# A change to a kernel

A Trainium2 kernel in Tile for eight cores. Each change is traced through the code before it is run; then its result is given, and at the end why.

## The inputs

From the reference program:

~~~python
D_MODEL = 1024
BATCH = 1
SEQ = 2048
DEPTH = 1
GRID_W = 64
D_MIX = 1024
EPS = 1e-6
HG_HEADS = 4
HG_DK = 128
HG_DV = 128
HG_KW = HG_HEADS * HG_DK
HG_VW = HG_HEADS * HG_DV
CHUNK = 64
ATT_HEADS = 8
ATT_KV_HEADS = 2
ATT_DH = 64
ATT_GROUP = ATT_HEADS // ATT_KV_HEADS
ATT_QW = ATT_HEADS * ATT_DH
ATT_KVW = ATT_KV_HEADS * ATT_DH
ROPE_THETA = 10000.0
Q_BLOCK = 128
D_IN = 2 * HG_KW + HG_KW + 2 * HG_VW + ATT_QW + 2 * ATT_KVW
D_FF = -(-8 * D_MODEL // (3 * 256)) * 256
kernel_name = "hybrid_hgrn2_axial_gqa_encoder"
_drawn_inputs = setup_float32
def setup_float32(seed: int = 0) -> dict:
    key = jax.random.key(0)
    ks = jax.random.split(key, 16)
    f32 = jnp.float32
    gain = lambda k, shape: 1.0 + 0.02 * jax.random.normal(k, shape, f32)
    return {
        "x": jax.random.normal(ks[0], (BATCH, SEQ, D_MODEL), f32),
        "norm1_w": gain(ks[1], (DEPTH, D_MODEL)),
        "w_in": jax.random.normal(ks[2], (DEPTH, D_MODEL, D_IN), f32) * D_MODEL ** -0.5,
        "lb_logits": 0.5 * jax.random.normal(ks[3], (2, DEPTH + 1, HG_KW), f32),
        "hg_norm_w": gain(ks[4], (DEPTH, HG_DV)),
        "q_norm_w": gain(ks[5], (DEPTH, ATT_DH)),
        "k_norm_w": gain(ks[6], (DEPTH, ATT_DH)),
        "att_norm_w": gain(ks[7], (DEPTH, ATT_QW)),
        "w_out": jax.random.normal(ks[8], (DEPTH, D_MIX, D_MODEL), f32) * D_MIX ** -0.5,
        "norm2_w": gain(ks[9], (DEPTH, D_MODEL)),
        "w_gate_up": jax.random.normal(ks[10], (DEPTH, D_MODEL, 2 * D_FF), f32) * D_MODEL ** -0.5,
        "w_down": jax.random.normal(ks[11], (DEPTH, D_FF, D_MODEL), f32) * D_FF ** -0.5,
        "final_norm_w": gain(ks[12], (D_MODEL,)),
    }
def setup_float32(seed=0):
    import zlib
    import numpy as np
    out = dict(_drawn_inputs(seed))
    spreads = {}
    factors = {'lb_logits': 3.491,
     'hg_norm_w': 7.853,
     'q_norm_w': 4.456,
     'k_norm_w': 4.398,
     'att_norm_w': 4.717,
     'norm2_w': 4.733,
     'final_norm_w': 2.893}
    for name, (base, spread) in spreads.items():
        noise = np.random.default_rng([zlib.crc32(name.encode()), seed]).standard_normal(out[name].shape)
        drawn = base * np.exp(spread * noise) if base else spread * noise
        out[name] = jnp.asarray(drawn.astype(out[name].dtype))
    for name, factor in factors.items():
        out[name] = (out[name] * factor).astype(out[name].dtype)
    return out
def setup_inputs():
    return {k: jnp.asarray(v).astype(jnp.bfloat16) for k, v in setup_float32(0).items()}
~~~

## The kernel

This version passes the check below. Parts that the changes do not touch are left out, as marked.

~~~python
import numpy as np
import concourse.bass as bass
from concourse.libnrt import TRN2_NUM_CORES_PER_NODE, PhysicalAddress
from concourse.replica_groups import get_dma_mask_from_physical, logical_to_physical_core_id
from concourse import mybir
from concourse.kernels.custom_comms.mesh import tile_mesh_allgather_device, tile_mesh_alltoall_device
ACT = mybir.ActivationFunctionType
ALU = mybir.AluOpType
AX = mybir.AxisListType
F32 = mybir.dt.float32
BF = mybir.dt.bfloat16
U8 = mybir.dt.uint8
GROUPS = [list(range(8))]
ROW = ("core_a", "core_b", "hbm")
EPS = 1e-6
def input_shard_spec():
    return {"x": (None, ROW, None)}
def _rope_table():
    t = np.arange(2048)
    freqs = 10000.0 ** (-np.arange(0, 32, 2, dtype=np.float32) / np.float32(32))
    row = (t // 64).astype(np.float32)
    col = (t % 64).astype(np.float32)
    ang = np.concatenate([row[:, None] * freqs, col[:, None] * freqs], axis=-1).astype(np.float32)
    return np.concatenate([np.cos(ang), np.sin(ang)], axis=-1).astype(np.float32)
def _masks():
    s = np.arange(128)[:, None]
    t = np.arange(128)[None, :]
    return np.concatenate([s <= t, s >= t], axis=1).astype(np.uint8)
def kernel(tc, ins, outs):
# ... lines 30 to 40 left out
    V, S, G, T, D = nc.vector, nc.scalar, nc.gpsimd, nc.tensor, nc.sync
    def bc(ap, shape):
        return ap.to_broadcast(shape)
    from contextlib import ExitStack
    with ExitStack() as st:
        P = st.enter_context(tc.sbuf_pool(name="persist", bufs=1))
        W = st.enter_context(tc.sbuf_pool(name="wts", bufs=1))
        R = st.enter_context(tc.sbuf_pool(name="rot", bufs=2))
        PS = st.enter_context(tc.psum_pool(name="ps", bufs=2))
        eps_t = P.tile([128, 1], F32, name="eps_t")
        V.memset(eps_t[:], EPS)
        warm = P.tile([128, 1], F32, name="warm")
        S.activation(warm[:], eps_t[:], ACT.Tanh)
        x_sb = P.tile([128, 2, 1024], BF, name="x_sb")
        for t in range(2):
            D.dma_start(out=x_sb[:, t, :], in_=x_in[t * 128:(t + 1) * 128, :])
        n1b = P.tile([128, 1024], BF, name="n1b", tag="bw", bufs=1)
        D.dma_start(out=n1b[:], in_=ins["norm1_w"][0].partition_broadcast(128))
        ident = P.tile([128, 128], BF, name="ident")
        D.dma_start(out=ident[:], in_=ident_dram[:, :])
        prow = P.tile([64, 128], BF, name="prow")
# ... lines 62 to 64 left out
        wkv = W.tile([128, 8, 256], BF, name="wkv", **D2)
        D.dma_start(out=wkv[:], in_=w_in[:, :, 3072:3328])
        wsec = {}
        def load_sec(name, c0):
            w = W.tile([128, 8, 512], BF, name="w_" + name, **D1)
            D.dma_start(out=w[:], in_=w_in[:, :, c0:c0 + 512])
            wsec[name] = w
        qkw = P.tile([128, 2, 64], BF, name="qkw")
        D.dma_start(out=qkw[:, 0, :], in_=ins["q_norm_w"][0].partition_broadcast(128))
        D.dma_start(out=qkw[:, 1, :], in_=ins["k_norm_w"][0].partition_broadcast(128))
        rope = P.tile([128, 2, 64], F32, name="rope")
# ... lines 76 to 86 left out
        mask = P.tile([128, 2, 128], U8, name="mask")
        D.dma_start(out=mask[:], in_=mask_dram[:, :].rearrange("p (d t) -> p d t", d=2))
        vr = W.tile([128, 2, 1024], BF, name="vr", **D2)
        vi = vr[:, 0, :].rearrange("p (t f) -> p t f", t=2)
        rmask = vr[:, 1, :]
        mS = W.tile([128, 2, 2, 4, 128], BF, name="mS", **D2)
        ones = P.tile([128, 128], BF, name="ones")
        G.memset(ones[:], 1.0)
        nhalf = P.tile([128, 16], F32, name="nhalf")
# ... lines 96 to 98 left out
        G.memset(rmask.rearrange("p (c t) -> p c t", t=64)[:, :, 0:1], 0.0)
        def rstd_of(dst, ss, n, inv):
            G.tensor_scalar(out=dst, in0=ss, scalar1=inv, scalar2=EPS, op0=ALU.mult, op1=ALU.add)
            G.tensor_tensor(out=dst, in0=dst, in1=nhalf[:, 0:n], op=ALU.pow)
        hT = W.tile([128, 8, 256], BF, name="hT", **D2)
        for t in range(2):
            h = R.tile([128, 1024], BF, name="h", tag="hrow")
            ss = R.tile([128, 1], F32, name="ss1", tag="ss1")
            S.activation(h[:], x_sb[:, t, :], ACT.Square, accum_out=ss[:])
            rs = R.tile([128, 1], F32, name="rs1", tag="rs1")
# ... lines 109 to 111 left out
            hp = PS.tile([128, 8, 128], BF, name="hp", tag="mm")
# ... lines 113 to 116 left out
        qka = R.tile([128, 2, 64], F32, name="qka", tag="jb", bufs=1)
        V.scalar_tensor_tensor(out=qka[:], in0=qkw[:], scalar=-1.0, in1=qkw[:], op0=ALU.mult, op1=ALU.max)
        qkm = P.tile([128, 2], F32, name="qkm")
        V.tensor_reduce(out=qkm[:], in_=qka[:], op=ALU.max, axis=AX.X)
        shift = P.tile([128, 1], F32, name="shift")
        V.scalar_tensor_tensor(out=shift[:], in0=qkm[:, 0:1], scalar=-4.0, in1=qkm[:, 1:2], op0=ALU.mult, op1=ALU.mult)
        rt = P.tile([128, 2, 2, 4, 32], F32, name="rt")
# ... lines 124 to 130 left out
        def rope_norm(ps_ap, nh, t, qk, dst_view):
            sqx = W.tile([128, 2, 8, 64], F32, name="sqx", **D2)
            sq = sqx[:, 0]
            S.activation(sq[:, 0:nh, :], ps_ap, ACT.Square)
            ssq = R.tile([128, 8], F32, name="ssq", tag="ssq")
            V.tensor_reduce(out=ssq[:, 0:nh], in_=sq[:, 0:nh, :], op=ALU.add, axis=AX.X)
            rq = R.tile([128, 8], F32, name="rq", tag="rq")
# ... lines 138 to 141 left out
            tmp = W.tile([128, 4, 8, 32], F32, name="ropetmp", **D2)
            for kind, e in enumerate([0, 1, 0, 1]):
                eng = V if kind < 2 else G
                eng.tensor_tensor(out=tmp[:, kind, 0:nh, :], in0=xv[:, :, :, e],
                                  in1=bc(rt[:, t, qk, kind, :].unsqueeze(1), [128, nh, 32]), op=ALU.mult)
            V.tensor_tensor(out=dst_view[:, :, 0:32], in0=tmp[:, 0, 0:nh, :], in1=tmp[:, 1, 0:nh, :], op=ALU.subtract)
            G.tensor_tensor(out=dst_view[:, :, 32:64], in0=tmp[:, 2, 0:nh, :], in1=tmp[:, 3, 0:nh, :], op=ALU.add)
        kvp = P.tile([128, 772], BF, name="kvp")
        KV = P.tile([128, 8, 772], BF, name="KV")
        vview = kvp[:, 512:772].rearrange("p (t v d) -> p t v d", t=2, v=2)
        G.memset(vview[:, :, :, 64:65], 1.0)
        EG = mybir.EngineType
        man = ExitStack()
        man.enter_context(tc.manual_schedule(engines={EG.PE}))
        kv_ps = PS.tile([128, 2, 256], F32, name="kv_ps", tag="mm")
        for t in range(2):
            for k in range(8):
                T.matmul(kv_ps[:, t, :], lhsT=hT[:, k, t * 128:(t + 1) * 128], rhs=wkv[:, k, :], start=(k == 0), stop=(k == 7))
        def proj_T(name, use):
            for hh in range(2):
                ps = PS.tile([128, 2, 256], F32, name="pT_" + name, tag="st", bufs=4)
                for i in range(2):
                    h = hh * 2 + i
                    for k in range(8):
                        T.matmul(ps[:, i, :], lhsT=wsec[name][:, k, h * 128:(h + 1) * 128], rhs=hT[:, k, :],
                                 start=(k == 0), stop=(k == 7))
                use(slice(hh * 512, hh * 512 + 512), ps[:].rearrange("p h t -> p (h t)"))
        tg = W.tile([128, 2, 1024], F32, name="tg", **D1)
        gg = W.tile([128, 2, 1032], F32, name="gg", **D1)
        bb = W.tile([128, 2, 1024], F32, name="bb", **D1)
        EE = W.tile([128, 4, 1024], BF, name="EE", **D1)
        qk3 = W.tile([128, 4, 1024], BF, name="qk3", **D1)
        G.memset(gg[:, :, 0:8], 0.0)
        def silu_of(idx):
            svt = W.tile([128, 1024], F32, name="sv", **D2)
            def use(cs, ps):
                sv = svt[:, cs]
                with tc.issue_after(lns[-1].ins):
                    tanhs.append(S.activation(sv, ps, ACT.Tanh, scale=0.5))
                V.scalar_tensor_tensor(out=qk3[:, idx, cs], in0=sv, scalar=1.0, in1=ps, op0=ALU.add, op1=ALU.mult)
            return use
        last = []
        tanhs = []
        def gate_of(d):
            def use(cs, ps):
                last.append(S.activation(tg[:, d, cs], ps, ACT.Tanh, scale=0.5))
            return use
        q_ps = []
        for t in range(2):
            ps = PS.tile([128, 512], F32, name="q_ps", tag="pv")
# ... lines 192 to 195 left out
        for t in range(2):
            ps = kv_ps[:, t, :]
            S.copy(out=vview[:, t, :, 0:64], in_=ps[:, 128:256].rearrange("p (v d) -> p v d", v=2))
            kn = R.tile([128, 2, 64], F32, name="kn", tag="kn", bufs=1)
            rope_norm(ps[:, 0:128].rearrange("p (v d) -> p v d", v=2), 2, t, 1, kn[:])
            kz = R.tile([128, 2, 128], BF, name="kz", tag="kz")
# ... lines 202 to 208 left out
        for t in range(2):
            kT_ps = PS.tile([128, 2, 128], BF, name="kT_ps", tag="mm")
# ... lines 211 to 214 left out
        qz = {}
        qns = []
        for t in range(2):
            ps = q_ps[t]
            qn = W.tile([128, 8, 2, 64], BF, name="qn", **D2)
# ... lines 220 to 224 left out
        def q_T(t):
            for v in range(2):
                qT_ps = PS.tile([128, 4, 128], BF, name="qT_ps", tag="mm")
                for g in range(4):
                    T.transpose(qT_ps[:, g, :], qns[t][:, v * 4 + g, :, :].rearrange("p v d -> p (v d)"), ident[:])
                z = P.tile([128, 4, 128], BF, name=f"qz{t}{v}")
                S.copy(out=z[:], in_=qT_ps[:])
                qz[t, v] = z
        proj_T("fb", gate_of(1))
        pT_ps = PS.tile([128, 64], BF, name="pT_ps", tag="mm")
        T.transpose(pT_ps[:, 0:64], prow[0:64, :], ident[0:64, 0:64])
        pT = P.tile([128, 37], F32, name="pT")
        V.tensor_copy(out=pT[:], in_=pT_ps[:, 0:37])
        n2w = pT[:, 29:37]
        attw = pT[:, 8:12]
        hgw_half = P.tile([128, 1], F32, name="hgw_half")
        V.tensor_scalar(out=hgw_half[:], in0=pT[:, 12:13], scalar1=0.5, scalar2=None, op0=ALU.mult)
        lbv = pT[:, 13:29].rearrange("p (d l h) -> p d l h", d=2, l=2)
        lth = P.tile([128, 2, 4], F32, name="lth")
        V.tensor_tensor(out=lth[:], in0=lbv[:, :, 0, :], in1=lbv[:, :, 1, :], op=ALU.subtract)
        S.activation(lth[:], lth[:], ACT.Tanh, scale=0.5)
        Ac = P.tile([128, 2, 4], F32, name="Ac")
        Bc = P.tile([128, 2, 4], F32, name="Bc")
        nAc = P.tile([128, 2, 4], F32, name="nAc")
        V.tensor_scalar(out=Ac[:], in0=lth[:], scalar1=-0.25, scalar2=0.25, op0=ALU.mult, op1=ALU.add)
        V.tensor_scalar(out=Bc[:], in0=lth[:], scalar1=0.25, scalar2=0.75, op0=ALU.mult, op1=ALU.add)
        V.tensor_scalar(out=nAc[:], in0=lth[:], scalar1=0.25, scalar2=-0.25, op0=ALU.mult, op1=ALU.add)
# ... lines 252 to 260 left out
        qin = W.tile([128, 2, 1024], BF, name="qin", **D2)
        kin = W.tile([128, 2, 1024], BF, name="kin", **D2)
        qx = W.tile([128, 2, 1024], BF, name="qx", **D2)
        kE = W.tile([128, 2, 1024], BF, name="kE", **D2)
        kp = W.tile([128, 2, 1024], BF, name="kp", **D2)
        qs = W.tile([128, 2, 512], BF, name="qs", **D2)
        V.tensor_tensor_scan(out=bb[:, 0, :], data0=rmask, data1=gg[:, 0, 8:1032], initial=0.0, op0=ALU.mult, op1=ALU.add)
        V.tensor_tensor_scan(out=bb[:, 1, :], data0=gg[:, 1, 7:1031], data1=rmask, initial=0.0, op0=ALU.add, op1=ALU.mult)
        b4 = bb[:].rearrange("p d (h c t) -> p d h c t", h=4, c=4)
        g4 = gg[:, 1, 8:1032].rearrange("p (h c t) -> p h c t", h=4, c=4)
        ref = P.tile([128, 2, 4, 4], F32, name="ref")
        tot = P.tile([128, 2, 4, 4], F32, name="tot")
        dif = P.tile([128, 2, 4, 4], F32, name="dif")
        V.tensor_copy(out=ref[:, 0], in_=b4[:, 0, :, :, 31])
        V.tensor_copy(out=tot[:, 0], in_=b4[:, 0, :, :, 63])
        V.tensor_copy(out=ref[:, 1], in_=b4[:, 1, :, :, 32])
        V.tensor_tensor(out=tot[:, 1], in0=b4[:, 1, :, :, 63], in1=g4[:, :, :, 63], op=ALU.add)
# ... lines 278 to 282 left out
        V.tensor_tensor(out=dif[:], in0=tot[:], in1=ref[:], op=ALU.subtract)
        sca = P.tile([128, 2, 2, 4, 4], F32, name="sca")
        scb = P.tile([128, 2, 4, 6], F32, name="scb")
        V.memset(scb[:], 0.0)
        pairs = P.tile([128, 2, 4, 4], F32, name="pairs")
# ... lines 288 to 314 left out
        for t in range(2):
            ps = PS.tile([128, 512], F32, name="i_ps", tag="pv")
            for k in range(8):
                T.matmul(ps[:], lhsT=hT[:, k, t * 128:(t + 1) * 128], rhs=wsec["ui"][:, k, :], start=(k == 0), stop=(k == 7))
            S.copy(out=vi[:, t, :], in_=ps[:])
        man.close()
        def ck(ap):
            return ap.rearrange("p (hc t) -> p hc t", t=64)
        def per_chunk(ap):
            return bc(ap.rearrange("p h c -> p (h c)").unsqueeze(2), [128, 16, 64])
        kT = W.tile([128, 2, 2, 4, 128], BF, name="kT", **D2)
        for d in range(2):
            S.activation(EE[:, 2 * d, :], bb[:, d, :], ACT.Exp, scale=(1.0 if d == 0 else -1.0))
            V.tensor_tensor(out=kin[:, d, :], in0=qk3[:, 1 + d, :], in1=EE[:, 2 * d + 1, :], op=ALU.mult)
            V.tensor_tensor(out=ck(kE[:, d, :]), in0=ck(kin[:, d, :]), in1=per_chunk(sca[:, 0, d]), op=ALU.mult)
            for t in range(2):
                ps = PS.tile([128, 4, 128], BF, name="kinT", tag="pv")
                for h in range(4):
                    T.transpose(ps[:, h, :], kE[:, d, h * 256 + t * 128:h * 256 + (t + 1) * 128], ident[:])
                S.copy(out=kT[:, d, t], in_=ps[:])
        T0b = W.tile([128, 2, 4, 128], BF, name="T0b", **D2)
        snd = W.tile([128, 8, 66], F32, name="snd", **D2)
        rcx = W.tile([128, 10, 66], F32, name="rcx", **D2)
        snd4 = snd[:].bitcast(BF)[:, :, 0:128].rearrange("p (h f) (d v) -> p d h f v", f=2, d=2)
        sndd = snd[:, :, 64:66].rearrange("p (h f) d -> p d h f", f=2)
        for d in range(2):
            ct = []
            for t in (d, 1 - d):
                ps = PS.tile([128, 4, 128], F32, name="ctr", tag="pv")
                for h in range(4):
                    T.matmul(ps[:, h, :], lhsT=kT[:, d, t, h, :], rhs=vi[:, t, h * 128:(h + 1) * 128],
                             start=(h == 0), stop=True, skip_group_check=True)
                ct.append(ps)
            S.copy(out=T0b[:, d], in_=ct[0][:])
            cs = R.tile([128, 4, 128], F32, name="cs", tag="cs", bufs=1)
            V.tensor_tensor(out=cs[:], in0=T0b[:, d], in1=bc(scb[:, d, :, 4:5], [128, 4, 128]), op=ALU.mult)
            V.tensor_tensor(out=snd4[:, d], in0=ct[1][:].rearrange("p h (f v) -> p h f v", f=2),
                            in1=cs[:].rearrange("p h (f v) -> p h f v", f=2), op=ALU.add)
            V.tensor_copy(out=sndd[:, d], in_=bc(scb[:, d, :, 5:6], [128, 4, 2]))
        tile_mesh_alltoall_device(tc, rcx[:, 1:9, :], snd[:], replica_groups=GROUPS)
        for d in range(2):
# ... lines 356 to 359 left out
            for i in range(2):
                G.tensor_tensor(out=qs[:, d, :].rearrange("p (h i s) -> p h i s", i=2, s=64)[:, :, i, :], in0=qv_[:, :, t2, i, :],
                                in1=bc(scb[:, d, :, 2 + i:3 + i], [128, 4, 64]), op=ALU.mult)
            for t in range(2):
                ps = PS.tile([128, 4, 128], F32, name="sc_ps", tag="pv")
                for i, kk in ((fi, kin), (se, kp)):
                    for h in range(4):
                        T.matmul(ps[:, h, i * 64:i * 64 + 64], lhsT=kk[:, d, h * 256 + t * 128:h * 256 + (t + 1) * 128],
                                 rhs=qv_[:, h, t, i, :], start=True, stop=True)
                V.copy_predicated(out=mS[:, d, t], mask=bc(mask[:, d, :].unsqueeze(1), [128, 4, 128]), data=ps[:])
        oS = W.tile([128, 1024], F32, name="oS", **D2)
        for hp_ in range(2):
            oT = PS.tile([128, 2, 256], F32, name="oT", tag="pv")
            first = True
            for i in range(2):
                h = hp_ * 2 + i
                for d in range(2):
                    t2 = 1 - d
                    for t in range(2):
                        T.matmul(oT[:, i, t * 128:(t + 1) * 128], lhsT=vi[:, t, h * 128:(h + 1) * 128], rhs=mS[:, d, t, h, :],
                                 start=first, stop=False, skip_group_check=True)
                        first = False
                    T.matmul(oT[:, i, t2 * 128:t2 * 128 + 128], lhsT=T0b[:, d, h, :], rhs=qs[:, d, h * 128:(h + 1) * 128],
                             start=False, stop=(d == 1), skip_group_check=True)
            oSc = S.copy(out=oS[:, hp_ * 512:hp_ * 512 + 512], in_=oT[:].rearrange("p h t -> p (h t)"))
        for d in range(2):
            G.tensor_tensor(out=ck(qx[:, d, :]), in0=ck(qin[:, d, :]), in1=per_chunk(sca[:, 1, d]), op=ALU.mult)
        nms = {}
        def pass1(t):
            mx = R.tile([128, 2, 4, 4], F32, name="mx", tag="mx")
            for g in range(4):
                for j in range(4):
                    for v in range(2):
                        s1 = PS.tile([128, 512], F32, name="s1", tag="st", bufs=4)
                        T.matmul(s1[:], lhsT=qz[t, v][:, g, :], rhs=KV[:, 2 * j:2 * j + 2, v * 256:v * 256 + 256], start=True, stop=True)
                        V.tensor_reduce(out=mx[:, v, g, j:j + 1], in_=s1[:], op=ALU.max, axis=AX.X)
                    yield
            nm = R.tile([128, 2, 4], BF, name="nm", tag="nm")
            V.tensor_reduce(out=nm[:], in_=mx[:], op=ALU.max, axis=AX.X, negate=True)
            nms[t] = nm
        def rows(t):
            nm = nms[t]
            for v in range(2):
                mp = PS.tile([128, 4, 128], F32, name="mp", tag="pv")
                for g in range(4):
                    T.matmul(mp[:, g, :], lhsT=bc(nm[:, v, g:g + 1], [128, 128]), rhs=ident[:], start=True, stop=True)
                r = 64 if v == 0 else 0
                S.copy(out=qz[t, v][r:r + 1, :, :], in_=mp[r:r + 1, :, :])
        pvS = [P.tile([128, 2, 4, 65], F32, name=f"pvS{t}") for t in range(2)]
        def pass2(t, bias):
            pv = [PS.tile([128, 4, 65], F32, name="pv", tag="mm") for v in range(2)]
            pts = {}
            def scores(kt):
                s, hh = kt // 2, kt % 2
                for v in range(2):
                    sp = PS.tile([128, 512], F32, name="sT", tag="st", bufs=4)
                    T.matmul(sp[:], lhsT=KV[:, s, v * 256 + hh * 128:v * 256 + (hh + 1) * 128],
                             rhs=qz[t, v][:].rearrange("p g q -> p (g q)"), start=True, stop=True)
                    pt = R.tile([128, 4, 128], BF, name="pt", tag="pt", bufs=6)
                    S.activation(pt[:].rearrange("p g q -> p (g q)"), sp[:], ACT.Exp, bias=bias)
                    pts[kt, v] = pt
            def values(kt):
                s, hh = kt // 2, kt % 2
                for v in range(2):
                    for g in range(4):
                        T.matmul(pv[v][:, g, :], lhsT=pts[kt, v][:, g, :],
                                 rhs=KV[:, s, 512 + hh * 130 + v * 65:512 + hh * 130 + (v + 1) * 65],
                                 start=(kt == 0 and g == 0), stop=(kt == 15), skip_group_check=True)
            scores(0)
            yield
            for kt in range(1, 16):
                scores(kt)
                yield
                values(kt - 1)
            values(15)
            for v in range(2):
                V.tensor_copy(out=pvS[t][:, v], in_=pv[v][:])
        def unsafe():
            ok = R.tile([128, 2, 8], BF, name="ok", tag="ok", bufs=1)
            le = R.tile([128, 2, 8], BF, name="le", tag="le", bufs=1)
            for t in range(2):
                l = pvS[t][:].rearrange("p v g d -> p (v g) d")[:, :, 64]
                V.tensor_scalar(out=le[:, t], in0=l, scalar1=1e30, scalar2=None, op0=ALU.is_le)
                V.scalar_tensor_tensor(out=ok[:, t], in0=l, scalar=1e-30, in1=le[:, t], op0=ALU.is_ge, op1=ALU.mult)
            cnt = PS.tile([1, 16], F32, name="cnt", tag="pv")
            T.matmul(cnt[:], lhsT=ones[:, 0:1], rhs=ok[:].rearrange("p t h -> p (t h)"), start=True, stop=True)
            low = R.tile([1, 1], F32, name="low", tag="low", bufs=1)
            V.tensor_reduce(out=low[:], in_=cnt[:], op=ALU.min, axis=AX.X)
            flag = R.tile([1, 1], mybir.dt.int32, name="flag", tag="flag", bufs=1)
            V.tensor_scalar(out=flag[:], in0=low[:], scalar1=127.5, scalar2=None, op0=ALU.is_lt)
            return flag
        def att_out(t):
            pv = [pvS[t][:, v] for v in range(2)]
            rl = R.tile([128, 2, 4, 1], F32, name="rl", tag="rl")
            for v in range(2):
                V.reciprocal(out=rl[:, v], in_=pv[v][:, :, 64:65])
                V.tensor_tensor(out=pv[v][:, :, 0:64], in0=pv[v][:, :, 0:64], in1=bc(rl[:, v], [128, 4, 64]), op=ALU.mult)
            of = pvS[t][:].rearrange("p v g d -> p (v g) d")[:, :, 0:64]
            jk = R.tile([128, 512], BF, name="jk", tag="jb", bufs=1)
            ss = R.tile([128, 1], F32, name="ssa", tag="ssa")
            S.activation(jk[:].rearrange("p (h d) -> p h d", d=64), of, ACT.Square, accum_out=ss[:])
            rs = R.tile([128, 1], F32, name="rsa", tag="rsa")
            rstd_of(rs[:], ss[:], 1, 1.0 / 512)
            ob = R.tile([128, 512], BF, name="ob", tag="ob", bufs=1)
            V.tensor_scalar(out=ob[:].rearrange("p (h d) -> p h d", d=64), in0=of, scalar1=rs[:], scalar2=None, op0=ALU.mult)
            ps = PS.tile([128, 4, 128], BF, name="oTp", tag="pv")
            for j in range(4):
                T.transpose(ps[:, j, :], ob[:, j * 128:(j + 1) * 128], ident[:])
            V.tensor_tensor(out=mixT[:, t, 4:8, :], in0=ps[:], in1=bc(attw.unsqueeze(2), [128, 4, 128]), op=ALU.mult)
        def run(*streams):
            live = list(streams)
            while live:
                for g in list(live):
                    if next(g, live) is live:
                        live.remove(g)
        p2 = pass2(0, shift[:])
        for _ in range(8):
            next(p2)
        rcb = rcx[:].bitcast(BF)
        stb = W.tile([128, 8, 2, 64], BF, name="stb", **D2)
        st32 = W.tile([128, 2, 8, 64], F32, name="st32", **D2)
        man = ExitStack()
        man.enter_context(tc.manual_schedule(engines={EG.DVE, EG.PE, EG.Activation}))
        if True:
            V.memset(st32[:, 0, 0, :], 0.0)
            V.memset(st32[:, 1, 7, :], 0.0)
# ... lines 486 to 492 left out
        Sst = W.tile([128, 8, 2, 64], BF, name="Sst", **D2)
# ... lines 494 to 496 left out
        Sv = W.tile([128, 2, 4, 128], BF, name="Sv", **D2)
        mixT = P.tile([128, 2, 8, 128], BF, name="mixT")
        oF = W.tile([128, 1024], F32, name="oF", **D2)
        osq = W.tile([128, 1024], BF, name="osq", **D2)
        rn = W.tile([128, 1024], F32, name="rn", **D2)
        hgw_q = P.tile([128, 1], F32, name="hgw_q")
        V.tensor_scalar(out=hgw_q[:], in0=hgw_half[:], scalar1=0.5, scalar2=None, op0=ALU.mult)
        def hg_out():
            V.tensor_copy(out=Sv[:, 0].rearrange("p h (f v) -> p h f v", f=2),
                          in_=Sst[:, :, 0, :].rearrange("p (h f) v -> p h f v", f=2))
            G.tensor_copy(out=Sv[:, 1].rearrange("p h (f v) -> p h f v", f=2),
                          in_=Sst[:, :, 1, :].rearrange("p (h f) v -> p h f v", f=2))
            yield
            cs2 = [slice(0, 512), slice(512, 1024)]
            oX = [PS.tile([128, 2, 256], F32, name="oX", tag="pv") for _ in range(2)]
            for hp_ in range(2):
                for i in range(2):
                    h = hp_ * 2 + i
                    for d in range(2):
                        T.matmul(oX[hp_][:, i, :], lhsT=Sv[:, d, h], rhs=qx[:, d, h * 256:(h + 1) * 256], start=(d == 0), stop=(d == 1))
                yield
            for hp_ in range(2):
                V.tensor_tensor(out=oF[:, cs2[hp_]], in0=oX[hp_][:].rearrange("p h t -> p (h t)"), in1=oS[:, cs2[hp_]], op=ALU.add)
            yield
            for hp_ in range(2):
                S.activation(osq[:, cs2[hp_]], oF[:, cs2[hp_]], ACT.Square, scale=0.5)
            yield
            nrm = [PS.tile([128, 512], F32, name="nrm", tag="pv") for _ in range(2)]
            for hp_ in range(2):
                T.matmul(nrm[hp_][:], lhsT=ones[:], rhs=osq[:, cs2[hp_]], start=True, stop=True)
            yield
            for hp_ in range(2):
                S.activation(rn[:, cs2[hp_]], nrm[hp_][:], ACT.Ln, scale=1.0 / 128, bias=eps_t[:])
                yield
            for hp_ in range(2):
                S.activation(rn[:, cs2[hp_]], rn[:, cs2[hp_]], ACT.Exp, scale=-0.5)
            yield
            for hp_ in range(2):
                V.scalar_tensor_tensor(out=oF[:, cs2[hp_]], in0=oF[:, cs2[hp_]], scalar=hgw_q[:], in1=rn[:, cs2[hp_]], op0=ALU.mult, op1=ALU.mult)
                V.tensor_tensor(out=mixT[:, :, 2 * hp_:2 * hp_ + 2, :].rearrange("p t h s -> p h t s"),
                                in0=oF[:, cs2[hp_]].rearrange("p (h t s) -> p h t s", h=2, t=2),
                                in1=qk3[:, 3, cs2[hp_]].rearrange("p (h t s) -> p h t s", h=2, t=2), op=ALU.mult)
                yield
        fnw = P.tile([128, 1024], BF, name="fnw", tag="bw", bufs=1)
        D.dma_start(out=fnw[:], in_=ins["final_norm_w"][:].partition_broadcast(128))
        wo = []
        for half in range(2):
            w = W.tile([128, 8, 512], BF, name="wo", **D1)
            D.dma_start(out=w[:], in_=w_out[:, :, half * 512:(half + 1) * 512])
            wo.append(w)
        gu = {}
        def load_gu(c):
            w = W.tile([128, 8, 2, 256], BF, name="gu", **D1)
            for j in range(2):
                D.dma_start(out=w[:, :, j, :], in_=w_gu[:, :, j * 2816 + c * 256:j * 2816 + (c + 1) * 256])
            gu[c] = w
        for c in range(11):
            load_gu(c)
        x1 = {}
        h2T = {}
        h2rows = {}
        def outproj(t):
            x1t = P.tile([128, 1024], F32, name=f"x1_{t}")
            x1[t] = x1t
            for half in range(2):
                ps = PS.tile([128, 512], F32, name="op", tag="mm")
                for k in range(8):
                    T.matmul(ps[:], lhsT=mixT[:, t, k, :], rhs=wo[half][:, k, :], start=(k == 0), stop=(k == 7))
                V.tensor_tensor(out=x1t[:, half * 512:(half + 1) * 512], in0=ps[:], in1=x_sb[:, t, half * 512:(half + 1) * 512], op=ALU.add)
            h = R.tile([128, 1024], BF, name="h2", tag="hrow")
            ss = R.tile([128, 1], F32, name="ss2", tag="ss1")
            S.activation(h[:], x1t[:], ACT.Square, accum_out=ss[:])
            rs = R.tile([128, 1], F32, name="rs2", tag="rs1")
            rstd_of(rs[:], ss[:], 1, 1.0 / 1024)
            V.tensor_scalar(out=h[:], in0=x1t[:], scalar1=rs[:], scalar2=None, op0=ALU.mult)
            h2rows[t] = h
        def h2_T(t):
            h = h2rows[t]
            hp = PS.tile([128, 8, 128], BF, name="h2p", tag="mm")
            for k in range(8):
                T.transpose(hp[:, k, :], h[:, k * 128:(k + 1) * 128], ident[:])
            h2 = P.tile([128, 8, 128], BF, name=f"h2T_{t}")
            V.tensor_tensor(out=h2[:], in0=hp[:], in1=bc(n2w.unsqueeze(2), [128, 8, 128]), op=ALU.mult)
            h2T[t] = h2
        acts = {}
        fall = {}
        def gate_up(t):
            act = R.tile([128, 22, 128], BF, name="act", tag="act", bufs=1)
            for c in (range(11) if t == 0 else [2, 3, 4, 5, 6, 7, 8, 9, 10, 0, 1]):
                ps = PS.tile([128, 2, 2, 128], F32, name="gu_ps", tag="mm")
                for j in range(2):
                    for f in range(2):
                        for k in range(8):
                            T.matmul(ps[:, j, f, :], lhsT=gu[c][:, k, j, f * 128:(f + 1) * 128], rhs=h2T[t][:, k, :],
                                     start=(k == 0), stop=(k == 7))
                th = R.tile([128, 2, 128], F32, name="th", tag="th")
                S.activation(th[:], ps[:, 0], ACT.Tanh, scale=0.5)
                sg = R.tile([128, 2, 128], F32, name="sg", tag="sg")
                V.scalar_tensor_tensor(out=sg[:], in0=th[:], scalar=1.0, in1=ps[:, 0], op0=ALU.add, op1=ALU.mult)
                V.tensor_tensor(out=act[:, 2 * c:2 * c + 2, :], in0=sg[:], in1=ps[:, 1], op=ALU.mult)
            acts[t] = act
        def down(t, between=None):
            act = acts[t]
            x2 = x1[t]
            ss2 = R.tile([128, 2], F32, name="ssf", tag="ssf")
            for half in range(2):
                ps = PS.tile([128, 512], F32, name="dn_ps", tag="mm")
                for f in range(22):
                    T.matmul(ps[:], lhsT=act[:, f, :], rhs=dn[f // 2][:, f % 2, half * 512:(half + 1) * 512],
                             start=(f == 0), stop=(f == 21))
                if half == 0 and between:
                    between()
                hs = slice(half * 512, (half + 1) * 512)
                V.scalar_tensor_tensor(out=x2[:, hs], in0=ps[:], scalar=0.5, in1=x1[t][:, hs], op0=ALU.mult, op1=ALU.add)
                junk = R.tile([128, 512], BF, name="junk3", tag="jb", bufs=1)
                S.activation(junk[:], x2[:, hs], ACT.Square, accum_out=ss2[:, half:half + 1])
            fin = R.tile([128, 1024], BF, name="fin", tag="hrow")
            ov = out.rearrange("(r t p) f -> t p r f", t=2, p=128)
            fall[t] = [W.tile([128, 8, 512], BF, name="fall", **D1) for _ in range(2)]
            rs = R.tile([128, 1], F32, name="rs3", tag="rs1")
            ss = R.tile([128, 1], F32, name="ss3", tag="ss1")
            V.tensor_tensor(out=ss[:], in0=ss2[:, 0:1], in1=ss2[:, 1:2], op=ALU.add)
            rstd_of(rs[:], ss[:], 1, 1.0 / 1024)
            with tc.collective(replica_groups=GROUPS, shared_outs=[f[:] for f in fall[t]], sems=2) as cc:
                hs_ = [slice(half * 512, (half + 1) * 512) for half in range(2)]
                for half in range(2):
                    hs = hs_[half]
                    V.scalar_tensor_tensor(out=fin[:, hs], in0=x2[:, hs], scalar=rs[:], in1=fnw[:, hs], op0=ALU.mult, op1=ALU.mult)
                    if t == 0:
                        cc.remote_dma_broadcast_einops(fall[t][half][:], fin[:, hs], remote_sem=cc.sems[half], repeat="R p f -> S p R f")
                if t == 0:
                    for half in range(2):
                        cc.wait_inc(cc.sems[half], 16, acquire=[fall[t][half][:]])
                else:
                    for arm in tc.SwitchCoreId([mybir.EngineType.Pool, mybir.EngineType.SP], n=TRN2_NUM_CORES_PER_NODE):
                        rank = arm.logical % 8
                        chip = [PhysicalAddress.from_phys(logical_to_physical_core_id(arm.logical - rank + r, arm.node_id_4)) for r in range(8)]
                        masks = [get_dma_mask_from_physical(c.phys, chip[0].phys) for c in chip]
                        for half in range(2):
                            cc.remote_dma(fall[t][half][:, rank], fin[:, hs_[half]], remote_sem=cc.sems[half], pid=chip[0].pnc,
                                          routing_id=chip[0].rid, dma_engine_mask=masks[rank])
                        if rank == 0:
                            for half in range(2):
                                cc.wait_inc(cc.sems[half], sum(m.bit_count() for m in masks), acquire=[fall[t][half][:]])
                                D.dma_start(out=ov[t][:, :, hs_[half]], in_=fall[t][half][:])
            if t == 0:
                for half in range(2):
                    D.dma_start(out=ov[t][:, :, hs_[half]], in_=fall[t][half][:])
        hg = hg_out()
        run(p2)
        p2 = pass2(1, shift[:])
        for _ in range(4):
            next(p2)
        run(p2, hg)
        flag = unsafe()
        man.close()
        dn = []
        for c in range(11):
            w = W.tile([128, 2, 1024], BF, name="dn", **D2)
            D.dma_start(out=w[:], in_=w_dn[:, 2 * c:2 * c + 2, :])
            dn.append(w)
        engines = [EG.PE, EG.DVE, EG.Activation]
        redo = nc.values_load(flag[:], engines=engines, min_val=0, max_val=1)
        for arm in tc.Switch({e: redo for e in engines}, 2):
            if arm == 1:
                for t in range(2):
                    run(pass1(t))
                    rows(t)
                    run(pass2(t, 0.0))
        att_out(0)
        outproj(0)
        h2_T(0)
        att_out(1)
        gate_up(0)
        outproj(1)
        down(0, lambda: h2_T(1))
        load_gu(0)
        load_gu(1)
        gate_up(1)
        down(1)
def _bf_eye():
    import ml_dtypes
    return np.eye(128).astype(ml_dtypes.bfloat16)
~~~

## The check

Each version is built for the chip and then run in the instruction-level simulator with its race detector on. The run must end, and the outputs must be finite and agree with the reference within bounds. A version can fail by a data race, a semaphore race, a deadlock, NaN or inf, wrong values, a read of memory that it has not written, or a refusal by the build. The simulator fills memory that was never written with NaN and refuses most reads of bytes that still belong to an earlier tile. Tile gives a tile its slot at its first write; tiles of one tag take their slots in the order in which the code first writes them, while other ready work may be reordered; a deadlock over slots is found when the kernel is built. The race detector takes semaphore waits and drains, with what follows from them, as order. Queue order serves between TensorE's matmuls and transposes, except in the row-tile case below; on another engine it does not order a compute instruction's write after an earlier compute instruction's read, whatever the distance. It also counts as data races, when nothing orders them, two engines on one PSUM bank and 32-partition quadrant, reads included; two matmuls from different row tiles of one tiling mode into one bank and quadrant; and two Pool instructions in which different Q7 cores both read or both write the same 16 partitions, the cores being counted from each operand's start partition. A wait on an engine's compute instruction covers its earlier compute instructions. Most reads of SBUF or PSUM bytes last written under another tensor's name are refused, padding included.

## Change 1, to the kernel above

~~~diff
--- before.py
+++ after.py
@@ -158,14 +158,13 @@
             for k in range(8):
                 T.matmul(kv_ps[:, t, :], lhsT=hT[:, k, t * 128:(t + 1) * 128], rhs=wkv[:, k, :], start=(k == 0), stop=(k == 7))
         def proj_T(name, use):
-            for hh in range(2):
-                ps = PS.tile([128, 2, 256], F32, name="pT_" + name, tag="st", bufs=4)
-                for i in range(2):
-                    h = hh * 2 + i
-                    for k in range(8):
-                        T.matmul(ps[:, i, :], lhsT=wsec[name][:, k, h * 128:(h + 1) * 128], rhs=hT[:, k, :],
-                                 start=(k == 0), stop=(k == 7))
-                use(slice(hh * 512, hh * 512 + 512), ps[:].rearrange("p h t -> p (h t)"))
+            ps = PS.tile([128, 4, 256], F32, name="pT_" + name, tag="st")
+            for h in range(4):
+                for k in range(8):
+                    T.matmul(ps[:, h, :], lhsT=wsec[name][:, k, h * 128:(h + 1) * 128], rhs=hT[:, k, :],
+                             start=(k == 0), stop=(k == 7))
+                if h % 2:
+                    use(slice((h - 1) * 256, (h + 1) * 256), ps[:, h - 1:h + 1, :].rearrange("p h t -> p (h t)"))
         tg = W.tile([128, 2, 1024], F32, name="tg", **D1)
         gg = W.tile([128, 2, 1032], F32, name="gg", **D1)
         bb = W.tile([128, 2, 1024], F32, name="bb", **D1)
@@ -331,7 +330,7 @@
                 ps = PS.tile([128, 4, 128], BF, name="kinT", tag="pv")
                 for h in range(4):
                     T.transpose(ps[:, h, :], kE[:, d, h * 256 + t * 128:h * 256 + (t + 1) * 128], ident[:])
-                S.copy(out=kT[:, d, t], in_=ps[:])
+                (S.copy if d == 0 else V.tensor_copy)(out=kT[:, d, t], in_=ps[:])
         T0b = W.tile([128, 2, 4, 128], BF, name="T0b", **D2)
         snd = W.tile([128, 8, 66], F32, name="snd", **D2)
         rcx = W.tile([128, 10, 66], F32, name="rcx", **D2)
@@ -345,7 +344,7 @@
                     T.matmul(ps[:, h, :], lhsT=kT[:, d, t, h, :], rhs=vi[:, t, h * 128:(h + 1) * 128],
                              start=(h == 0), stop=True, skip_group_check=True)
                 ct.append(ps)
-            S.copy(out=T0b[:, d], in_=ct[0][:])
+            V.tensor_copy(out=T0b[:, d], in_=ct[0][:])
             cs = R.tile([128, 4, 128], F32, name="cs", tag="cs", bufs=1)
             V.tensor_tensor(out=cs[:], in0=T0b[:, d], in1=bc(scb[:, d, :, 4:5], [128, 4, 128]), op=ALU.mult)
             V.tensor_tensor(out=snd4[:, d], in0=ct[1][:].rearrange("p h (f v) -> p h f v", f=2),
@@ -381,7 +380,7 @@
                         first = False
                     T.matmul(oT[:, i, t2 * 128:t2 * 128 + 128], lhsT=T0b[:, d, h, :], rhs=qs[:, d, h * 128:(h + 1) * 128],
                              start=False, stop=(d == 1), skip_group_check=True)
-            oSc = S.copy(out=oS[:, hp_ * 512:hp_ * 512 + 512], in_=oT[:].rearrange("p h t -> p (h t)"))
+            V.tensor_copy(out=oS[:, hp_ * 512:hp_ * 512 + 512], in_=oT[:].rearrange("p h t -> p (h t)"))
         for d in range(2):
             G.tensor_tensor(out=ck(qx[:, d, :]), in0=ck(qin[:, d, :]), in1=per_chunk(sca[:, 1, d]), op=ALU.mult)
         nms = {}
@@ -389,10 +388,10 @@
             mx = R.tile([128, 2, 4, 4], F32, name="mx", tag="mx")
             for g in range(4):
                 for j in range(4):
+                    s1 = PS.tile([128, 2, 512], F32, name="s1", tag="st")
                     for v in range(2):
-                        s1 = PS.tile([128, 512], F32, name="s1", tag="st", bufs=4)
-                        T.matmul(s1[:], lhsT=qz[t, v][:, g, :], rhs=KV[:, 2 * j:2 * j + 2, v * 256:v * 256 + 256], start=True, stop=True)
-                        V.tensor_reduce(out=mx[:, v, g, j:j + 1], in_=s1[:], op=ALU.max, axis=AX.X)
+                        T.matmul(s1[:, v], lhsT=qz[t, v][:, g, :], rhs=KV[:, 2 * j:2 * j + 2, v * 256:v * 256 + 256], start=True, stop=True)
+                        V.tensor_reduce(out=mx[:, v, g, j:j + 1], in_=s1[:, v], op=ALU.max, axis=AX.X)
                     yield
             nm = R.tile([128, 2, 4], BF, name="nm", tag="nm")
             V.tensor_reduce(out=nm[:], in_=mx[:], op=ALU.max, axis=AX.X, negate=True)
@@ -411,18 +410,18 @@
             pts = {}
             def scores(kt):
                 s, hh = kt // 2, kt % 2
+                sp = PS.tile([128, 2, 512], F32, name="sT", tag="st")
                 for v in range(2):
-                    sp = PS.tile([128, 512], F32, name="sT", tag="st", bufs=4)
-                    T.matmul(sp[:], lhsT=KV[:, s, v * 256 + hh * 128:v * 256 + (hh + 1) * 128],
+                    T.matmul(sp[:, v], lhsT=KV[:, s, v * 256 + hh * 128:v * 256 + (hh + 1) * 128],
                              rhs=qz[t, v][:].rearrange("p g q -> p (g q)"), start=True, stop=True)
-                    pt = R.tile([128, 4, 128], BF, name="pt", tag="pt", bufs=6)
-                    S.activation(pt[:].rearrange("p g q -> p (g q)"), sp[:], ACT.Exp, bias=bias)
-                    pts[kt, v] = pt
+                pt = R.tile([128, 2, 4, 128], BF, name="pt", tag="pt", bufs=3)
+                S.activation(pt[:].rearrange("p v g q -> p (v g q)"), sp[:].rearrange("p v f -> p (v f)"), ACT.Exp, bias=bias)
+                pts[kt] = pt
             def values(kt):
                 s, hh = kt // 2, kt % 2
                 for v in range(2):
                     for g in range(4):
-                        T.matmul(pv[v][:, g, :], lhsT=pts[kt, v][:, g, :],
+                        T.matmul(pv[v][:, g, :], lhsT=pts[kt][:, v, g, :],
                                  rhs=KV[:, s, 512 + hh * 130 + v * 65:512 + hh * 130 + (v + 1) * 65],
                                  start=(kt == 0 and g == 0), stop=(kt == 15), skip_group_check=True)
             scores(0)
@@ -455,17 +454,21 @@
                 V.reciprocal(out=rl[:, v], in_=pv[v][:, :, 64:65])
                 V.tensor_tensor(out=pv[v][:, :, 0:64], in0=pv[v][:, :, 0:64], in1=bc(rl[:, v], [128, 4, 64]), op=ALU.mult)
             of = pvS[t][:].rearrange("p v g d -> p (v g) d")[:, :, 0:64]
-            jk = R.tile([128, 512], BF, name="jk", tag="jb", bufs=1)
+            jk = R.tile([128, 8, 64], BF, name="jk", tag="jb", bufs=1)
             ss = R.tile([128, 1], F32, name="ssa", tag="ssa")
-            S.activation(jk[:].rearrange("p (h d) -> p h d", d=64), of, ACT.Square, accum_out=ss[:])
+            V.scalar_tensor_tensor(out=jk[:], in0=of, scalar=1.0, in1=of, op0=ALU.mult, op1=ALU.mult, accum_out=ss[:])
             rs = R.tile([128, 1], F32, name="rsa", tag="rsa")
             rstd_of(rs[:], ss[:], 1, 1.0 / 512)
+            yield
             ob = R.tile([128, 512], BF, name="ob", tag="ob", bufs=1)
             V.tensor_scalar(out=ob[:].rearrange("p (h d) -> p h d", d=64), in0=of, scalar1=rs[:], scalar2=None, op0=ALU.mult)
+            yield
+            yield
             ps = PS.tile([128, 4, 128], BF, name="oTp", tag="pv")
             for j in range(4):
                 T.transpose(ps[:, j, :], ob[:, j * 128:(j + 1) * 128], ident[:])
             V.tensor_tensor(out=mixT[:, t, 4:8, :], in0=ps[:], in1=bc(attw.unsqueeze(2), [128, 4, 128]), op=ALU.mult)
+            yield
         def run(*streams):
             live = list(streams)
             while live:
@@ -519,7 +522,7 @@
                 V.tensor_tensor(out=oF[:, cs2[hp_]], in0=oX[hp_][:].rearrange("p h t -> p (h t)"), in1=oS[:, cs2[hp_]], op=ALU.add)
             yield
             for hp_ in range(2):
-                S.activation(osq[:, cs2[hp_]], oF[:, cs2[hp_]], ACT.Square, scale=0.5)
+                V.scalar_tensor_tensor(out=osq[:, cs2[hp_]], in0=oF[:, cs2[hp_]], scalar=0.25, in1=oF[:, cs2[hp_]], op0=ALU.mult, op1=ALU.mult)
             yield
             nrm = [PS.tile([128, 512], F32, name="nrm", tag="pv") for _ in range(2)]
             for hp_ in range(2):
@@ -555,34 +558,43 @@
         x1 = {}
         h2T = {}
         h2rows = {}
-        def outproj(t):
-            x1t = P.tile([128, 1024], F32, name=f"x1_{t}")
-            x1[t] = x1t
+        for t in range(2):
+            x1[t] = P.tile([128, 1024], F32, name=f"x1_{t}")
+            h2T[t] = P.tile([128, 8, 128], BF, name=f"h2T_{t}")
+        def outproj(t, tag):
+            x1t = x1[t]
+            h = R.tile([128, 1024], BF, name="h2", tag="hrow")
+            ss2 = R.tile([128, 2], F32, name="ss2", tag="ssf")
             for half in range(2):
-                ps = PS.tile([128, 512], F32, name="op", tag="mm")
+                hs = slice(half * 512, (half + 1) * 512)
+                ps = PS.tile([128, 512], F32, name="op", tag=tag)
                 for k in range(8):
                     T.matmul(ps[:], lhsT=mixT[:, t, k, :], rhs=wo[half][:, k, :], start=(k == 0), stop=(k == 7))
-                V.tensor_tensor(out=x1t[:, half * 512:(half + 1) * 512], in0=ps[:], in1=x_sb[:, t, half * 512:(half + 1) * 512], op=ALU.add)
-            h = R.tile([128, 1024], BF, name="h2", tag="hrow")
-            ss = R.tile([128, 1], F32, name="ss2", tag="ss1")
-            S.activation(h[:], x1t[:], ACT.Square, accum_out=ss[:])
+                    if k % 4 == 3:
+                        yield
+                V.tensor_tensor(out=x1t[:, hs], in0=ps[:], in1=x_sb[:, t, hs], op=ALU.add)
+                V.scalar_tensor_tensor(out=h[:, hs], in0=x1t[:, hs], scalar=1.0, in1=x1t[:, hs], op0=ALU.mult, op1=ALU.mult, accum_out=ss2[:, half:half + 1])
+            ss = R.tile([128, 1], F32, name="ss2s", tag="ss1")
+            V.tensor_tensor(out=ss[:], in0=ss2[:, 0:1], in1=ss2[:, 1:2], op=ALU.add)
             rs = R.tile([128, 1], F32, name="rs2", tag="rs1")
             rstd_of(rs[:], ss[:], 1, 1.0 / 1024)
+            yield
             V.tensor_scalar(out=h[:], in0=x1t[:], scalar1=rs[:], scalar2=None, op0=ALU.mult)
             h2rows[t] = h
-        def h2_T(t):
+            yield
+        def h2_T(t, tag):
             h = h2rows[t]
-            hp = PS.tile([128, 8, 128], BF, name="h2p", tag="mm")
+            hp = PS.tile([128, 8, 128], BF, name="h2p", tag=tag)
             for k in range(8):
                 T.transpose(hp[:, k, :], h[:, k * 128:(k + 1) * 128], ident[:])
-            h2 = P.tile([128, 8, 128], BF, name=f"h2T_{t}")
-            V.tensor_tensor(out=h2[:], in0=hp[:], in1=bc(n2w.unsqueeze(2), [128, 8, 128]), op=ALU.mult)
-            h2T[t] = h2
+            V.tensor_tensor(out=h2T[t][:], in0=hp[:], in1=bc(n2w.unsqueeze(2), [128, 8, 128]), op=ALU.mult)
         acts = {}
         fall = {}
-        def gate_up(t):
-            act = R.tile([128, 22, 128], BF, name="act", tag="act", bufs=1)
-            for c in (range(11) if t == 0 else [2, 3, 4, 5, 6, 7, 8, 9, 10, 0, 1]):
+        def gate_up(t, chunks):
+            if t not in acts:
+                acts[t] = R.tile([128, 22, 128], BF, name="act", tag="act", bufs=1)
+            act = acts[t]
+            for c in chunks:
                 ps = PS.tile([128, 2, 2, 128], F32, name="gu_ps", tag="mm")
                 for j in range(2):
                     for f in range(2):
@@ -594,7 +606,6 @@
                 sg = R.tile([128, 2, 128], F32, name="sg", tag="sg")
                 V.scalar_tensor_tensor(out=sg[:], in0=th[:], scalar=1.0, in1=ps[:, 0], op0=ALU.add, op1=ALU.mult)
                 V.tensor_tensor(out=act[:, 2 * c:2 * c + 2, :], in0=sg[:], in1=ps[:, 1], op=ALU.mult)
-            acts[t] = act
         def down(t, between=None):
             act = acts[t]
             x2 = x1[t]
@@ -645,9 +656,17 @@
         hg = hg_out()
         run(p2)
         p2 = pass2(1, shift[:])
-        for _ in range(4):
-            next(p2)
-        run(p2, hg)
+        def middle():
+            ao = att_out(0)
+            for _ in range(3):
+                yield
+            for _ in hg:
+                yield next(ao, None)
+            yield from ao
+            yield from outproj(0, "pv")
+            yield
+            h2_T(0, "pv")
+        run(p2, middle())
         flag = unsafe()
         man.close()
         dn = []
@@ -655,7 +674,9 @@
             w = W.tile([128, 2, 1024], BF, name="dn", **D2)
             D.dma_start(out=w[:], in_=w_dn[:, 2 * c:2 * c + 2, :])
             dn.append(w)
-        engines = [EG.PE, EG.DVE, EG.Activation]
+        run(att_out(1))
+        gate_up(0, range(4))
+        engines = [EG.PE, EG.DVE, EG.Activation, EG.Pool]
         redo = nc.values_load(flag[:], engines=engines, min_val=0, max_val=1)
         for arm in tc.Switch({e: redo for e in engines}, 2):
             if arm == 1:
@@ -663,16 +684,16 @@
                     run(pass1(t))
                     rows(t)
                     run(pass2(t, 0.0))
-        att_out(0)
-        outproj(0)
-        h2_T(0)
-        att_out(1)
-        gate_up(0)
-        outproj(1)
-        down(0, lambda: h2_T(1))
+                    run(att_out(t))
+                run(outproj(0, "mm"))
+                h2_T(0, "mm")
+                gate_up(0, range(4))
+        run(outproj(1, "mm"))
+        gate_up(0, range(4, 11))
+        down(0, lambda: h2_T(1, "mm"))
         load_gu(0)
         load_gu(1)
-        gate_up(1)
+        gate_up(1, [2, 3, 4, 5, 6, 7, 8, 9, 10, 0, 1])
         down(1)
 def _bf_eye():
     import ml_dtypes
~~~

### Trace

1. The hunks in order.
- `proj_T`: one two-bank `st` tile [128,4,256] F32, default `bufs` (2) in place of four one-bank slots.
- `kT` (d=1), `T0b` and `oS` evacuations move from `S.copy` to `V.tensor_copy`; the name `oSc` goes.
- `pass1`, `pass2`: `s1` and `sp` become [128,2,512], two slots; `pt` becomes [128,2,4,128], `bufs=3`.
- `att_out`: a generator; Square becomes a Vector op with `accum_out`.
- `osq`: Square moves to Vector.
- `outproj`, `h2_T`, `gate_up`: tag argument, generator, chunk list; `x1` and `h2T` created up front.
- `middle()` interleaves `att_out(0)`, `hg_out`, `outproj(0)`, `h2_T(0)` with `pass2(1)`.
- The tail: `att_out(1)` and four chunks come before the Switch; Pool joins it; the arm recomputes.

2. PSUM space. `ps` in `proj_T` is 4×256×4 = 4096 bytes, two banks. `sp` and `s1` are 2×512×4 = 4096 bytes. Tag `st` takes 2×2 = 4 banks, `mm` 2, `pv` 2, eight in all, as with 4×1 before.

3. `proj_T` banks. h=0,1 fill bytes 0–2047 (bank 0), h=2,3 bank 1. `use` runs at h=1 on bank 0 while TensorE begins h=2 in bank 1: does a collision arise? The banks differ. The `start` of h=1 clears bits over bank 0, but group h=0 is already complete; the Trainium skill (PSUM) says only bits are cleared, not data. At h=3 the slice is 512:1024 and `ps[:, 2:4, :]`, matching the old `hh=1`.

4. Could `proj_T` block under the manual PE order? A silu tile frees after a Tanh issued after `lns[-1]`. That Ln was already traced, so its projections lie earlier in PE order. The wait points backwards only. Capacity is again four halves.

5. Vector evacuations. `kT`, `T0b` and `oS` are SBUF outputs of PSUM reads with one PSUM input each, legal for Vector. `T0b` feeds the `cs` multiply on the same engine; Tile tracks that read-after-write through tile accesses. Is `oSc` read elsewhere? No printed line reads it; lines 486 to 496 are partly left out, so this remains unsettled and is not charged.

6. `pass2` by hand. kt=0: `sp` slot 0, matmuls into banks 0 and 1, one Exp over 1024 elements, `pt` slot 0. A PSUM ACTIVATE may take up to 4K in the free dim. kt=1: `sp` slot 1, `pt` slot 1, then `values(0)`. kt=2: `sp` slot 0 waits for Exp(0), earlier in order. kt=3: `pt` slot 0 needs `values(0)`, which was written during trip 1. kt=15: `pt` slot 0 needs `values(12)`, written in trip 13. No forward wait. `pts[kt][:, v, g, :]` is [128,128], the old operand; the flattened v,(g q) order matches `sp`'s v,f order. `pt` space: 3×2048 = 6×1024 bytes.

7. `pass1`: `s1[:, v]` is one bank; Vector reduces bank 0 while PE fills bank 1. Different banks, no collision.

8. `middle()` against the `pv` slots. p2 gives 16 yields; middle waits three, then pairs each hg step with an ao step. hg yields 11 times: Sv, oX0, oX1, add, square, nrm, Ln, Ln, Exp, and two products. ao yields four times. First writes on `pv`: oX0 (slot 0), oX1 (slot 1), then the add in hg step 4 reads both, then `oTp` in ao step 4, then `nrm` 0 and 1 in hg step 6. `oTp`'s reader, the `mixT` multiply, is issued before `nrm`. Every slot's release precedes its next taker on the in-order engines.

9. Is `mixT` complete when `outproj(0)` reads k=0..7? Columns 0–3 come from the last two hg steps and 4–7 from ao step 4, both before `yield from outproj`. `mixT` and `x_sb` are persistent. The pass's `pv` accumulators hold both `mm` slots, and `outproj(0, "pv")` avoids them. Its yields split an accumulation group across score and value matmuls, but those write other banks, so `has_written` in the `op` bank is untouched.

10. `wo` is now read inside the manual section. Could its load wait on something later? `wo` is written after the D1 tiles of the projections, and the last reader of `qk3` is hg's product, ahead of `outproj(0)`. `gu` loads are later in code, and the old version held all eleven `gu` beside `wo`, because `outproj(1)` followed full `gate_up(0)`. The demand is not larger.

11. `accum_out` on `scalar_tensor_tensor`. The Vector skill page describes ops that also write an accumulator; it does not say for this op that the accumulation is a sum. `(1·x)·x` summed gives the Square result, into F32 [128,1]. Inputs are SBUF at the same partitions, out is bf16 in `jk` or `h`. `ss2` columns 0 and 1 are both written before their add. `osq` is 0.25·oF·oF = (0.5·oF)², the same value.

12. Does normalising `pvS[0]` before `unsafe()` spoil the flag? `att_out` writes columns 0:64; `unsafe` reads column 64. Untouched, so the flag has the same value, and the same for `rl`.

13. The arm. Engines used: PE, Vector, Scalar, and Pool through `rstd_of`; all four are in `engines`, and there is no DMA. `pass2(t, 0.0)` rewrites all of `pvS[t]` before `att_out(t)`; `x1[0]`, `h2T[0]` and act chunks 0–3 are rewritten under the same tile. `acts[0]` exists already, so no second `act` tile is taken. `h2rows[0]` is rebound, but its only later reader is `h2_T(0)` within the arm.

14. The tail. `gate_up(0, range(4))` plus `range(4, 11)` fills all 22 act columns before `down(0)`. `outproj(1)` follows `att_out(1)`; `h2_T(1)` runs in `down(0)`; `gate_up(1)` keeps its list with 0 and 1 last, after the reloads. `h` on `hrow`: h2(0), possibly the arm's, h2(1), fin: each needs a tile whose last reader is earlier. `mm` in `gate_up(0)` follows the `pvS[1]` copies.

15. Weighing: no printed line yields a fault. The riskiest access is `outproj(0, "pv")` inside the manual section, closed by the order in `middle()` and by `pv`'s readers preceding each reuse. What remains is the accumulator form in step 11 and the unprinted `oSc` uses. A pass is the forecast.

Verdict before the run: it passes the check (chance of passing: 80 in 100).

### Result

The version passed the check.

## Why change 1 passed

A near version deadlocked:

~~~text
concourse.bass_interp.DeadlockException: Deadlock detected!
Tile gu_948 (needed by I-949, InstDMACopy from kernel.py::554) is waiting for a slot of tag 'u8' of pool 'wts' (bufs=11); all of that tag's slots are held by gu_921, gu_924, gu_927, gu_930, gu_933, gu_936, gu_939, gu_942, gu_945, wo_917, wo_919.
If the tiles on a line above must be live at the same time, raise bufs= for their tag or give some of them another tag.
Core 0, ins I-952, InstDMACopy from kernel.py::554 deadlocked waiting for instruction I-949, InstDMACopy from kernel.py::554 to start in instruction I-952
[cut]
~~~

From that version to this one:

~~~diff
--- before.py
+++ after.py
@@ -591,9 +591,9 @@
         acts = {}
         fall = {}
-        def gate_up(t):
+        def gate_up(t, chunks):
             if t not in acts:
                 acts[t] = R.tile([128, 22, 128], BF, name="act", tag="act", bufs=1)
             act = acts[t]
-            for c in (range(11) if t == 0 else [2, 3, 4, 5, 6, 7, 8, 9, 10, 0, 1]):
+            for c in chunks:
                 ps = PS.tile([128, 2, 2, 128], F32, name="gu_ps", tag="mm")
                 for j in range(2):
@@ -676,5 +676,5 @@
             dn.append(w)
         run(att_out(1))
-        gate_up(0)
+        gate_up(0, range(4))
         engines = [EG.PE, EG.DVE, EG.Activation, EG.Pool]
         redo = nc.values_load(flag[:], engines=engines, min_val=0, max_val=1)
@@ -688,10 +688,11 @@
                 run(outproj(0, "mm"))
                 h2_T(0, "mm")
-                gate_up(0)
+                gate_up(0, range(4))
         run(outproj(1, "mm"))
+        gate_up(0, range(4, 11))
         down(0, lambda: h2_T(1, "mm"))
         load_gu(0)
         load_gu(1)
-        gate_up(1)
+        gate_up(1, [2, 3, 4, 5, 6, 7, 8, 9, 10, 0, 1])
         down(1)
 def _bf_eye():
~~~

The weak place is tag `u8` of pool `wts`. The message gives it 11 slots; the tiles wanted are two `wo` and eleven `gu`, thirteen in all. So `gu[9]` and `gu[10]` can load only after earlier tiles are released.

In the near version the full `gate_up(0)` stood both before the Switch and inside its arm. The message lists two `wo` and nine `gu` as holders, `gu[0]` to `gu[8]`; the tenth, gu_948, waits. No holder can leave early: `wo` is read by `outproj(0)` in the arm and by `outproj(1)` after it, `gu[0]` and `gu[1]` again in the arm, and `gu[2]` to `gu[8]` in `gate_up(1)`. Yet the first `gate_up(0)` needs `gu[9]` before the Switch, and instructions outside the Switch cannot be interleaved with those inside it.

`gate_up(0, range(4))`, in both places, keeps every read of a `gu` tile up to the join within `gu[0]` to `gu[3]`. After it, `gu[0]` and `gu[1]` have no reader left (`load_gu(0)` and `load_gu(1)` make new tiles for `gate_up(1)`), and `outproj(1)` frees `wo`; then `gate_up(0, range(4, 11))` can get its two loads. The earlier kernel ran `gate_up(0)` once, after its Switch, so chunks 0 and 1 freed their slots. The message shows the held slots and the waiting load; the deciding rule is that a tile's release depends on all its accessors, so its slot is held until its last reader.

On a chip. No chip run of this version is shown, and a pass in the simulator leaves that open.

The trace in hindsight. The forecast was right, but step 10, which should have decided it, is false: "the old version held all eleven `gu` beside `wo`". That is 13 tiles against 11 slots; the old version held nine `gu` beside two `wo`, and `gu[9]` and `gu[10]` took slots released later. Its "The demand is not larger" skipped the new reads of `gu[0]` to `gu[3]` inside the arm, which step 13 passed over too: those of `gu[0]` and `gu[1]` delay their release to the join. The real risk was therefore never tested.

The run settles two doubts for the checker: `oSc` (step 5) and the accumulator as a sum (step 11). Step 4 rested on left-out lines about `lns`. The recounts in steps 2, 6 and 8 (8 banks, 16 and 11 yields) hold.

To carry over. When a change makes a Switch arm repeat work done before it, list the rotating weight tiles that the arm reads, and check that the work ahead of the Switch needs no load whose slot is released only by the arm or by what follows it.
